# A change to a kernel

A Trainium2 kernel in raw Bass. Each change is traced through the code before it is run; then its result is given, and at the end why.

## The inputs

From the reference program:

~~~python
D_MODEL = 1024
BATCH = 1
SEQ = 256
DEPTH = 2
GRID_W = 64
CTX_LEN = 256
N_MIXERS = 4
Q_BLOCK = 128
ROPE_THETA = 10000.0
NORM_EPS = 1e-6
CONV_WIDTH = 31
CONV_PAD = CONV_WIDTH // 2
GQA_HEADS = 16
GQA_KV_HEADS = 4
GQA_GROUP = GQA_HEADS // GQA_KV_HEADS
GQA_HEAD_DIM = D_MODEL // GQA_HEADS
POOL_WINDOWS = (2, 4, 8, 16)
POOL_GROUP = D_MODEL // len(POOL_WINDOWS)
MLA_HEADS = 16
MLA_NOPE = 64
MLA_ROPE = 32
MLA_V = 64
MLA_QK = MLA_NOPE + MLA_ROPE
MLA_Q_LORA = 768
MLA_KV_LORA = 256
D_FF = 4 * D_MODEL
N_CONV = (DEPTH + 3) // N_MIXERS
N_GQA = (DEPTH + 2) // N_MIXERS
N_POOL = (DEPTH + 1) // N_MIXERS
N_MLA = DEPTH // N_MIXERS
MEM_LEN = 256
EPS = 1e-6
N_NORMS = 8
D_FF_2 = 2816
RW_HEADS = 8
RW_HEAD_DIM = 64
RW_WIDTH = RW_HEADS * RW_HEAD_DIM
RW_DECAY_RANK = 64
RW_AAA_RANK = 64
RW_GATE_RANK = 128
RW_LN_EPS = 64e-5
RW_SIZES = (RW_WIDTH, RW_WIDTH, RW_WIDTH, RW_DECAY_RANK, RW_AAA_RANK, RW_GATE_RANK)
RT_HEADS = 4
RT_KEY_DIM = 128
RT_VAL_DIM = 128
def setup_inputs(seed=0):
    out = dict(first_inputs(seed))
    for name, value in second_inputs(seed + 1).items():
        if name != "x":
            out[name + "_2"] = value
    return out
def setup_inputs(seed=0):
    import zlib
    import numpy as np
    out = dict(_drawn_inputs(seed))
    spreads = {}
    factors = {'conv_b_dw': 3.282,
     'conv_ln_b': 5.32,
     'gqa_q_norm': 8.0,
     'gqa_k_norm': 8.0,
     'rw_ln_g_2': 4.845,
     'rw_ln_b_2': 4.373,
     'rt_gn_g_2': 3.887,
     'rt_gn_b_2': 3.958,
     'dsa_q_norm_g_2': 6.167,
     'dsa_kv_norm_g_2': 8.0,
     'sc_conv_b_2': 48.675}
    for name, (base, spread) in spreads.items():
        noise = np.random.default_rng([zlib.crc32(name.encode()), seed]).standard_normal(out[name].shape)
        drawn = base * np.exp(spread * noise) if base else spread * noise
        out[name] = __import__('jax').numpy.asarray(drawn.astype(out[name].dtype))
    for name, factor in factors.items():
        out[name] = (out[name] * factor).astype(out[name].dtype)
    return out
~~~

## The kernel

This version passes the check below. Parts that the changes do not touch are left out, as marked.

~~~python
from contextlib import ExitStack, contextmanager
import numpy as np
import concourse.bass as bass
from concourse import mybir
F32 = mybir.dt.float32
F32R = mybir.dt.float32r
ACT = mybir.ActivationFunctionType
ALU = mybir.AluOpType
AX = mybir.AxisListType.X
P = 128
T = 256
D = 1024
KT = D // P
# ... lines 14 to 21 left out
TAPS = 31
PAD = TAPS // 2
# ... lines 24 to 36 stand in the diff
RW_LEVELS = 6
TOPK = 64
# ... lines 39 to 41 left out
VECTORS = (
    [("c", 16), ("b_mod", 96), ("norm1", 16), ("norm2", 16), ("dw", TAPS * KT), ("dw_b", KT), ("ln_g", KT),
# ... lines 44 to 50 left out
def columns(table):
    at, n = {}, 0
    for name, width in table:
        at[name] = (n, width)
        n += width
# ... lines 56 to 74 stand in the diff
    c = {"ident": np.eye(P, dtype=f), "ones": np.ones((P, P), f)}
    c["blk"] = (p[:, None] // 64 == p[None, :] // 64).astype(f)
    def rotation(half):
        m = np.zeros((P, P), f)
        for i in range(P):
            first = i % (2 * half) < half
# ... lines 81 to 113 left out
    return np.ascontiguousarray(np.concatenate([c[n].astype(f) for n, _ in CONSTS], 1))
def k_panels(w):
    n = w.shape[1] // P
    return w.reshape(KT, P, n, P).transpose(2, 1, 0, 3).reshape(n, P, D)
# ... lines 118 to 120 left out
def head_columns():
    heads = [8 * n + 4 * x + i for n in range(2) for i in range(4) for x in range(2)]
    return np.concatenate([np.arange(64 * h, 64 * h + 64) for h in heads])
def row_panels(w):
    return w.reshape(-1, P, D)
def weight_stream(a):
    out = []
    def add(*panels):
# ... lines 129 to 147 stand in the diff
        gate, up = (k_panels(a[n][layer, which]) for n in ("ffn_w_gate_2", "ffn_w_up_2"))
        down = row_panels(a["ffn_w_down_2"][layer, which])
        add(gate[0:1], up[0:1], np.stack([gate[1:], up[1:], down[:-1]], 1), down[-1:])
    def memory(layer):
        return np.concatenate([k_panels(a["xa_wk_2"][layer]), k_panels(a["xa_wv_2"][layer])])
# ... lines 153 to 179 left out
def vector_columns(a):
# ... lines 181 to 191 left out
    }
    return np.ascontiguousarray(np.concatenate([v[n] for n, _ in VECTORS], 1))
# ... lines 194 to 200 stand in the diff
    def step(self, ins, name=None):
        self.n += 1
        if name is not None:
            self.plan[self.key, name] = self.n
    def base(self, name):
        self.plan[self.key, name] = self.n
# ... lines 207 to 212 left out
def build(nc, const, vec, xs, mem, weights, out, plan):
    with ExitStack() as ctx:
        def sb(name, *shape, dt=F32):
            return ctx.enter_context(nc.sbuf_tensor(name, [P, *shape], dt))
        def sem(name):
            return ctx.enter_context(nc.semaphore(name))
# ... lines 219 to 229 left out
        MOD = sb("MOD", 96, 2)
# ... lines 231 to 233 left out
        with ExitStack() as convolution:
            HID = convolution.enter_context(nc.sbuf_tensor("HID", [P, 11, 2, 2 * T], F32R))
            CH = convolution.enter_context(nc.sbuf_tensor("CH", [P, 2, KT, 2 * T], F32R))
        arena = sb("arena", 22528)
        ps = ctx.enter_context(nc.psum_tensor("ps", [P, 8, 512], F32))
# ... lines 239 to 244 left out
        pe_done, act_done, dve_done, pool_done = (sem(f"{k}_done") for k in ("pe", "act", "dve", "pool"))
        sems = {"pe": pe_done, "act": act_done, "dve": dve_done, "pool": pool_done, "native": natives_done,
                "split": splits_used}
        def at(key, name):
            return plan.get((key, name), 1)
# ... lines 250 to 256 left out
        def v(name, i=0, n=1):
            start, _ = VEC_AT[name]
            return vecs[:, start + i:start + i + n]
        def area(at, *shape):
            n = int(np.prod(shape))
            assert at + n <= 22528, (at, shape)
            ap = arena[:, at:at + n]
            if len(shape) == 2:
                ap = ap.rearrange("p (a b) -> p a b", a=shape[0])
            if len(shape) == 3:
                ap = ap.rearrange("p (a b c) -> p a b c", a=shape[0], b=shape[1])
            return ap
# ... lines 269 to 276 left out
        TILE_STEPS = {1: (3, 1), 2: (5, 2)}
# ... lines 278 to 281 left out
        LAT = slice(T, 2 * T)
        ACC = lambda k: ps[:, 4 + k // 2, (k % 2) * T:(k % 2 + 1) * T]
# ... lines 284 to 297 stand in the diff
        SGT, SUT = area(1024, 2, T), area(1536, 2, T)
        KQ = area(0, 8, 2 * T)
# ... lines 300 to 302 left out
        ROT = area(8192, 2, 2 * T)
        KQR = area(9216, 2, 2 * T)
# ... lines 305 to 311 stand in the diff
        AS = area(13312, 64, 4)
        Y = area(0, KT, T)
# ... lines 314 to 316 left out
        half_gain = lambda half: lambda k: HG[:, half, k:k + 1]
# ... lines 318 to 366 left out
        def _(sp):
# ... lines 368 to 383 left out
        def _(pe):
            s = Steps("pe", pe, plan)
            panels, natives = [0], [0]
            sections = []
            def panel(i=None, back=0):
# ... lines 389 to 413 left out
            splits = [0]
            def split_panel(i=None):
# ... lines 416 to 418 left out
                pe.wait_ge(lowers_ready, splits[0] if i is None else splits[0] + i * TURN)
# ... lines 420 to 445 left out
            def split_section(tag, size):
                plan["panel", tag], plan["split", tag] = panels[0], splits[0]
                sections.append((panels[0], size))
            def split_tile(dst, name, first=True, halves=lambda half, k: HS2[:, half, k, :]):
                w = split_panel()
                for k in range(KT):
                    ins = three_products(dst, w, slice(k * P, (k + 1) * P), halves(0, k), halves(1, k),
                                         first and k == 0, k == KT - 1)
                ins.then_inc(splits_used, 1)
                plan["split", name] = splits[0]
            def hidden_loop(tag, tiles, kinds):
# ... lines 457 to 461 left out
                def up(t, i=None):
# ... lines 463 to 495 left out
                for t in range(2 + n * body, tiles):
                    up(t)
                    plan["split", tag + ".last_up"] = splits[0]
                    down(t - 1)
                down(tiles - 1)
                plan["split", tag + ".last"] = splits[0]
            def mod_panel(g, q):
                k, right = q // 2, q % 2
# ... lines 504 to 511 stand in the diff
                                    stop=(k == KT - 1), skip_group_check=True)
                used(ins, f"mod{g}")
            def mod_turned(g):
                pe.wait_ge(act_done, at("act", f"mod_row{g}"))
# ... lines 516 to 522 stand in the diff
                    pe.wait_ge(*(after("act", f"{tag}sq{k}") if k else after("dve", f"{tag}_fold")))
# ... lines 524 to 534 left out
            for q in range(6, GROUP_PANELS):
                mod_panel(0, q)
# ... lines 537 to 544 stand in the diff
                if j >= 2:
                    pe.wait_ge(dve_done, at("dve", f"glu{j - 2}"))
                else:
                    pe.wait_ge(act_done, at("act", "n0rms"))
# ... lines 549 to 562 stand in the diff
                pe.wait_ge(act_done, at("act", f"diag{n}"))
# ... lines 564 to 595 stand in the diff
            for j in range(2, KT):
                if j >= 4:
# ... lines 598 to 604 stand in the diff
                    first_two((ps[:, 0, :], ps[:, 1, :]), (True, True), "mlp0", conv_halves)
                if p < 2:
                    continue
                if p >= 4:
# ... lines 609 to 620 stand in the diff
                pe.wait_ge(act_done, at("act", "n2rms"))
                s.step(pe.matmul(ps[:, 2 + u % 2, :], blk, SQ[:, u % 2, :], start=True, stop=True).then_inc(pe_done, 1), f"kq_sum{u}")
            def query_sums(u):
                pe.wait_ge(act_done, at("act", f"kq_sq{u}"))
                pe.wait_ge(act_done, at("act", "kq_rms0"))
                pick = blk.rearrange("p (x c) -> p x c", x=2)[:, :, 0]
# ... lines 627 to 644 left out
            def value_rows(n):
                w = split_panel()
                for k in range(4 * n, 4 * n + 4):
                    cut = slice(k % 4 * T, k % 4 * T + T)
                    for t in range(4):
                        x = [CH[:, half, k, t * P:(t + 1) * P] for half in range(2)]
                        dst = ps[:, 4 + t // 2, (t % 2) * T:(t % 2 + 1) * T]
                        pe.matmul(dst, x[0], w[0][:, cut], start=(k == 0 and t % 2 == 0), stop=False, skip_group_check=True)
                        pe.matmul(dst, x[0], w[1][:, cut], start=False, stop=False, skip_group_check=True)
# ... lines 654 to 668 stand in the diff
            kq_rotated(2)
# ... lines 670 to 766 left out
            def row_products(tag, tiles, src, wait, first=0, last=None):
# ... lines 768 to 776 left out
            def out_tiles(tag, wait):
                order = [*range(4, KT), *range(4)]
# ... lines 779 to 1209 left out
        def _(act):
# ... lines 1211 to 1220 left out
            def rms(tag, width, n, eps=eps6):
                act.wait_ge(pe_done, at("pe", tag + "sum"))
                s.step(act.activation(RS[:, 0, 0:width], ps[:, 2, 0:width], ACT.Sqrt, bias=eps, scale=1.0 / n).then_inc(act_done, 1),
                       tag + "rms")
            def mod_norm(tag, layer, which, segs, wait, last, shift=True, square=True, before=None):
                t0, t1 = min(segs) * T, (max(segs) + 1) * T
                if last:
                    act.wait_ge(*after(*last))
# ... lines 1229 to 1231 left out
                for k in range(KT if shift else 0):
                    for g in segs:
                        act.wait_ge(dve_done, at("dve", f"{tag}g{k}_{g}"))
                        m = layer * 48 + 24 * which + k
                        ins = act.activation(H[:, k, g * T:(g + 1) * T], H[:, k, g * T:(g + 1) * T], ACT.Identity,
                                             bias=MOD[:, m, g:g + 1])
                        s.step(ins.then_inc(act_done, 1), f"{tag}h{k}" if g == segs[-1] else None)
            def upper(tag, n, i=None):
                split = at("split", tag) + n
                panel = SPLIT_AT[split] if split < len(SPLIT_AT) else at("panel", tag) + n
                value = 16 * (panel // RING + 1)
                act.wait_ge(full[panel % RING], value if i is None else value + i * 16 * (TURN // RING))
# ... lines 1244 to 1246 left out
                act.copy(WS[:, split % HALVES, 0, :], ring[:, panel % RING, :]).then_inc(uppers_ready, 1)
# ... lines 1248 to 1253 left out
            def input_uppers(tag, src, wait, free, bias=None):
# ... lines 1255 to 1299 left out
                if nxt:
                    uppers(nxt, kinds - 1, 2)
# ... lines 1302 to 1309 stand in the diff
            act.wait_ge(inputs_in[0], 16)
            act.wait_ge(inputs_in[2], 16)
            squares("n0", lambda k: X[:, k, :], lambda k: H[:, k, :], KT)
            rms("n0", 2 * T, D)
            mod_row(0)
            uppers("pw1", 0, 2)
# ... lines 1316 to 1324 left out
            for j in range(KT):
                uppers("pw1", 2 * j + 3, min(2 * j + 5, 2 * KT))
                act.wait_ge(splits_used, at("split", f"pw1_{j}_1"))
                if j >= 2:
                    act.wait_ge(dve_done, at("dve", f"glu{j - 2}"))
# ... lines 1330 to 1332 left out
            taps = matrix_taps()
            def diagonals(first, last):
                for n in range(first, last):
                    tap, j = taps[n]
                    if n >= DIAGS:
                        act.wait_ge(pe_done, at("pe", f"tap{n - DIAGS}"))
                    for half in range(2):
                        w = DWS[:, half, tap * KT + j:tap * KT + j + 1].bitcast(F32)
                        s.step(act.activation(DIAG[:, n % DIAGS, half, :], ident, ACT.Identity, scale=w).then_inc(act_done, 1), f"diag{n}")
            s.step(act.copy(DWS[:, 0, :], v("dw", 0, TAPS * KT)).then_inc(act_done, 1), "dw_u")
            for j in range(CONV_TILES, KT):
                act.wait_ge(dve_done, at("dve", f"glu{j}"))
# ... lines 1345 to 1365 stand in the diff
                       f"ln_h{k}")
                act.wait_ge(act_done, s.n)
                s.step(act.copy(CH[:, 0, k, :], H[:, k, :]).then_inc(act_done, 1), f"pw2_u{k}")
# ... lines 1369 to 1379 left out
            for k in range(KT):
                for g in range(2):
                    part = slice(g * T, (g + 1) * T)
                    act.wait_ge(dve_done, at("dve", f"n1g{k}_{g}"))
                    s.step(act.activation(CH[:, 0, k, part], H[:, k, part], ACT.Identity, bias=mlp_shift(0, g)(k)).then_inc(act_done, 1),
# ... lines 1385 to 1388 left out
            for p, (kind, t) in enumerate(MLP0):
                if kind == "up":
                    act.wait_ge(splits_used, at("split", "mlp0") + max(p + 1, 2))
# ... lines 1392 to 1394 left out
                if p + HALVES < len(MLP0):
                    upper("mlp0", p + HALVES)
                elif p < len(MLP0) - 1:
# ... lines 1398 to 1403 stand in the diff
            for k in range(KT):
                for g in range(2):
                    part = slice(g * T, (g + 1) * T)
# ... lines 1407 to 1412 stand in the diff
                       f"kq_rms{u}")
# ... lines 1414 to 1418 left out
            for u in range(UNITS):
# ... lines 1420 to 1426 left out
                s.step(act.activation(KQ[:, u, :], got, ACT.Identity, scale=v("gqa_q") if u >= KEYS else 1.0).then_inc(act_done, 1), f"kq_raw{u}")
# ... lines 1428 to 1439 left out
            s.step(act.activation(QR, ps[:, 2, 0:32], ACT.Sqrt, bias=eps6, scale=1.0 / 64).then_inc(act_done, 1), "q_rms")
            act.wait_ge(splits_used, at("split", "gv"))
            for q in range(2):
                s.step(act.copy(GV[:, 2 * q:2 * q + 2, :], ps[:, 4 + q, :].rearrange("p (t c) -> p t c", t=2)).then_inc(act_done, 1), "gv")
            act.wait_ge(pe_done, at("pe", "memsum"))
            s.step(act.activation(RS[:, 0, 0:T], ps[:, 3, 0:T], ACT.Sqrt, bias=eps6, scale=1.0 / D).then_inc(act_done, 1), "memrms")
# ... lines 1446 to 1457 left out
            def pt(tag, units, w):
# ... lines 1459 to 1462 left out
                s.step(act.copy(PT[:, w % 2, 0:L], ps[:, 4 + w % 2, 0:L]).then_inc(act_done, 1), f"{tag}_pt{w}")
            n_pairs = len(GQA_PAIRS)
            for p in range(n_pairs + 3):
                w = p - 2
                if 0 <= w < n_pairs:
# ... lines 1468 to 1470 left out
                    for x in range(2):
                        s.step(act.copy(PT2[:, w % 2, x, :], ps[:, 4 + x, :]).then_inc(act_done, 1), f"gqa_pt{w}")
# ... lines 1473 to 1482 left out
            for b in range(4):
                act.wait_ge(dve_done, at("dve", f"gqa_o{4 * b + 3}"))
                s.step(act.copy(HS2[:, 0, 2 * b:2 * b + 2, :], GO[:, 2 * b:2 * b + 2, :]).then_inc(act_done, 1), f"go_high{b}")
# ... lines 1486 to 1492 left out
            def scaled(tag, k):
                s.step(act.activation(TMP[:, k, :], ACC(k), ACT.Identity, scale=POST_GAIN[tag](k)).then_inc(act_done, 1), f"{tag}_s{k}")
# ... lines 1495 to 1518 left out
            def pre_norm(tag, gain, wait, first=False):
                for k in range(KT):
                    act.wait_ge(*after(*wait(k)))
                    s.step(act.activation(HS2[:, 0, k, :], XL(k), ACT.Identity, scale=gain(k)).then_inc(act_done, 1), f"{tag}_u{k}")
# ... lines 1523 to 1536 left out
            def memory_out(tag, i, bank):
                if i < 2:
                    evacuate(f"{tag}_kv{i}", "native", XK[:, 2 * i:2 * i + 2, :], ps[:, bank, :].rearrange("p (x t) -> p x t", x=2))
                else:
                    half = slice((2 * i - 4) * P, (2 * i - 2) * P)
                    evacuate(f"{tag}_kv{i}", "native", XV[:, :, half].rearrange("p t (x c) -> p t x c", x=2),
                             ps[:, bank, :].rearrange("p (x t c) -> p t x c", x=2, t=2))
            def xattn(tag, which, wait, nxt):
                for k in range(KT):
                    act.wait_ge(*after(*wait(k)))
                    s.step(act.activation(XG[:, k, :], XL(k), ACT.Identity, scale=gain_of(which - 1)(k)).then_inc(act_done, 1), f"{tag}_g{k}")
# ... lines 1548 to 1560 left out
            def group_roots(tag, rr, n, eps):
                for q in range(2):
                    act.wait_ge(pe_done, at("pe", f"{tag}_var{q}"))
                    s.step(act.activation(rr[:, q, :], ps[:, 2 + q, :], ACT.Sqrt, bias=eps, scale=1.0 / n).then_inc(act_done, 1), f"{tag}_rms{q}")
# ... lines 1565 to 1591 left out
            for m in range(4):
                s.step(act.activation(LW[:, m * T:(m + 1) * T], ps[:, m // 2, (m % 2) * T:(m % 2 + 1) * T], ACT.Sigmoid,
                                      bias=v("w0", m)).then_inc(act_done, 1))
# ... lines 1595 to 1667 left out
            for q in range(2):
                s.step(act.copy(DQ[:, 2 * q:2 * q + 2, :], ps[:, q, :].rearrange("p (m t) -> p m t", m=2)).then_inc(act_done, 1), "ds_q")
# ... lines 1670 to 1681 left out
            for q in range(2):
                s.step(act.copy(Y[:, 2 * q:2 * q + 2, :], ps[:, q, :].rearrange("p (m t) -> p m t", m=2)).then_inc(act_done, 1), f"yc{q}")
            act.wait_ge(dve_done, at("dve", "yd3"))
            s.step(act.copy(YU[:, 4:KT, :], Y[:, 4:KT, :]).then_inc(act_done, 1), "y_high1")
            act.wait_ge(act_done, at("act", "yc1"))
            s.step(act.copy(YU[:, 0:4, :], Y[:, 0:4, :]).then_inc(act_done, 1), "y_high0")
# ... lines 1688 to 1693 left out
        def _(dve):
            s = Steps("dve", dve, plan)
            mod = lambda layer, which, k, g: MOD[:, layer * 48 + which * 8 + k, g:g + 1]
            def gain_shift(n, layer, gain, which):
                sc = MOD[:, layer * 48 + which * 8:layer * 48 + which * 8 + 8, :]
                s.step(dve.scalar_tensor_tensor(out=GS[:, n, :, :], in0=sc, scalar=1.0,
                                                in1=gain.unsqueeze(2).to_broadcast([P, KT, 2]),
                                                op0=ALU.add, op1=ALU.mult).then_inc(dve_done, 1))
# ... lines 1702 to 1705 left out
            def mod_norm(tag, n, segs):
                t0 = min(segs) * T
                invert(tag, len(segs) * T)
                for k in range(KT):
                    for g in segs:
                        s.step(dve.scalar_tensor_tensor(
                            out=H[:, k, g * T:(g + 1) * T], in0=X[:, k, g * T:(g + 1) * T],
                            scalar=GS[:, n, k, g:g + 1], in1=RS[:, 0, g * T - t0:(g + 1) * T - t0],
                            op0=ALU.mult, op1=ALU.mult).then_inc(dve_done, 1), f"{tag}g{k}_{g}")
            def lower(tag, n, i=None):
                split = at("split", tag) + n
                panel = SPLIT_AT[split] if split < len(SPLIT_AT) else at("panel", tag) + n
# ... lines 1718 to 1751 left out
            def hidden_dve(tag, tiles, kinds, nxt=None, held_x=None):
# ... lines 1753 to 1755 left out
                steps, _ = TILE_STEPS[kinds]
                body = TURN // per
                def step_(t, i=None):
                    held = range(after_up(t, kinds) + HALVES, after_up(t + 1, kinds) + HALVES)
                    held = [n for n in held if n < per * tiles]
                    first = t == 0 and i is None
# ... lines 1762 to 1765 left out
                    if kinds == 2:
                        up = q0 + after_up(t, kinds) + 1
                        dve.wait_ge(splits_used, up if i is None else up + i * TURN)
# ... lines 1769 to 1813 left out
            for n, which in enumerate((1, 7, 9, 15)):
                s.step(dve.tensor_scalar(HG[:, n, :], v("norm_g", which * 8, 8), 0.5, None, ALU.mult).then_inc(dve_done, 1), "half_gains")
            def mod_add(g):
                dve.wait_ge(pe_done, at("pe", f"mod_turned{g}"))
# ... lines 1818 to 1824 stand in the diff
            invert("n0", 2 * T)
            for k in range(KT):
                s.step(dve.tensor_tensor(H[:, k, :], X[:, k, :], RS[:, 0, :], ALU.mult).then_inc(dve_done, 1), f"n0_x{k}")
            mod_add(0)
            dve.wait_ge(dve_done, s.n)
            gain_shift(0, 0, v("norm1", 0, 8), 1)
# ... lines 1831 to 1833 left out
            for k in range(KT):
                for g in range(2):
                    part = slice(g * T, (g + 1) * T)
                    s.step(dve.tensor_scalar(CV[:, k, part], H[:, k, part], GS[:, 0, k, g:g + 1], mod(0, 0, k, g), ALU.mult,
# ... lines 1838 to 1840 left out
                s.step(dve.tensor_tensor(CH[:, 1, k, :], CV[:, k, :], CH[:, 0, k, :].bitcast(F32), ALU.subtract).then_inc(dve_done, 1),
# ... lines 1842 to 1851 stand in the diff
                for tap, j in taps[first:done[0]]:
                    src = U[:, j, :, tap:tap + T]
                    w = v("dw", tap * KT + j)
                    if tap == 0:
                        dve.wait_ge(dve_done, at("dve", f"glu{j}"))
                        ins = dve.tensor_scalar(cv(j), src, w, v("dw_b", j), ALU.mult, ALU.add)
                    else:
                        dve.wait_ge(dve_done, at("dve", f"tap{tap - 1}_{j}"))
                        ins = dve.scalar_tensor_tensor(out=cv(j), in0=src, scalar=w, in1=cv(j), op0=ALU.mult, op1=ALU.add)
                    s.step(ins.then_inc(dve_done, 1), f"tap{tap}_{j}")
# ... lines 1862 to 1864 left out
            for j in range(KT):
# ... lines 1866 to 1870 left out
                s.step(dve.tensor_tensor(U[:, j, :, PAD:PAD + T],
                                         ps[:, 2 * (j % 2), :].rearrange("p (g t) -> p g t", g=2),
                                         SG[:, j % 2, :].rearrange("p (g t) -> p g t", g=2), ALU.mult).then_inc(dve_done, 1), f"glu{j}")
                if 1 <= j < KT - 1:
                    convolve(GATE_TAPS)
            dve.wait_ge(act_done, at("act", "dw_u"))
            s.step(dve.tensor_tensor(DWS[:, 1, :], v("dw", 0, TAPS * KT), DWS[:, 0, :].bitcast(F32), ALU.subtract).then_inc(dve_done, 1), "dw_l")
            for j in range(CONV_TILES, KT):
                dve.wait_ge(act_done, at("act", f"high{j}"))
# ... lines 1880 to 1888 stand in the diff
            for k in range(CONV_TILES + 1, KT):
                dve.wait_ge(act_done, at("act", f"conv{k}"))
            for k in range(KT):
                s.step(dve.tensor_tensor(CV[:, k, :], CV[:, k, :], RS[:, 1, :], ALU.subtract).then_inc(dve_done, 1), f"ln_c{k}")
            lowers("pw2", 0, 2)
            dve.wait_ge(act_done, at("act", "ln_rms"))
            s.step(dve.reciprocal(RS[:, 0, :], RS[:, 0, :]).then_inc(dve_done, 1))
# ... lines 1896 to 1907 stand in the diff
                s.step(dve.tensor_tensor(CH[:, 1, k, :], H[:, k, :], CH[:, 0, k, :].bitcast(F32),
                                         ALU.subtract).then_inc(dve_done, 1), f"pw2_l{k}")
            next_lower = lambda j: lower("pw2", j + HALVES) if j + HALVES < KT else lower("mlp0", j + HALVES - KT)
# ... lines 1911 to 1927 left out
            for p, (kind, t) in enumerate(MLP0):
                got = ps[:, TILE_BANK[p % 4], :]
                if kind == "up":
# ... lines 1931 to 1935 left out
                    s.step(dve.tensor_copy(HID[:, slot, 0, :], RELU2[:, t % 2, :]).then_inc(dve_done, 1))
                    dve.wait_ge(dve_done, s.n)
                    s.step(dve.tensor_tensor(HID[:, slot, 1, :], RELU2[:, t % 2, :], HID[:, slot, 0, :].bitcast(F32),
                                             ALU.subtract).then_inc(dve_done, 1), f"mlp0_h{t}")
                else:
                    dve.wait_ge(splits_used, at("split", "mlp0") + p + 1)
                    for g in range(2):
                        gated_add(got[:, g * T:(g + 1) * T], mod(0, 5, t % 8, g), t % 8, g, f"mlp0_x{t % 8}" if t >= 24 else None)
                    plan["dve", f"mlp0_e{p}"] = s.n
                if p + HALVES < len(MLP0):
                    lower("mlp0", p + HALVES)
                elif p < len(MLP0) - 1:
# ... lines 1948 to 1953 stand in the diff
                dve.wait_ge(act_done, at("act", f"gqa_u{k}"))
                for g in range(2):
                    part = slice(g * T, (g + 1) * T)
                    s.step(dve.scalar_tensor_tensor(out=CH[:, 1, k, part], in0=H[:, k, part], scalar=mod(1, 0, k, g),
# ... lines 1958 to 1966 left out
            def kq_rotated(w):
# ... lines 1968 to 1970 left out
                for half in range(2):
                    sin = c("gqa_sin")[:, half * T:(half + 1) * T] if w < KEYS else c("gqa_sin")[:, T:2 * T]
                    ins = dve.tensor_tensor(ROT[:, w % 2, half * T:(half + 1) * T], ps[:, 6 + w % 2, half * T:(half + 1) * T],
# ... lines 1974 to 1979 stand in the diff
            lower("gqa", 7)
            kq_rotated(0)
            lower("gqa", 8)
            kq_rotated(1)
            lowers("gqa", 9, 11)
# ... lines 1985 to 2068 left out
            for k in range(KT):
                if k < 6:
                    dve.wait_ge(pe_done, at("pe", f"mlp1.acc{k // 2}"))
                else:
                    dve.wait_ge(splits_used, at("split", "mlp1.last"))
# ... lines 2074 to 2446 left out
        def _(pool):
# ... lines 2448 to 2489 left out
    plan = {}
    for _ in range(2):
        nc = bacc.Bacc("TRN2", target_bir_lowering=False, num_devices=1)
        ins = [nc.dram_tensor(n, arrays[n].shape, F32, kind="ExternalInput").ap() for n in arrays]
# ... lines 2494 to 2496 left out
def kernel(**inputs):
# ... lines 2498 to 2500 left out
    nc, _ = make(bacc, arrays)
    y = run(nc, [arrays], core_ids=[0]).results[0]["y"]
    return np.ascontiguousarray(y.transpose(2, 1, 0)).reshape(1, T, D)
~~~

## The check

Each version is built for the chip and then run in the instruction-level simulator with its race detector on. The run must end, and the outputs must be finite and agree with the reference within bounds. A version can fail by a data race, a semaphore race, a deadlock, NaN or inf, wrong values, a read of memory that it has not written, or a refusal by the build. The simulator fills memory that was never written with NaN and refuses most reads of bytes that still belong to an earlier tile.

## Change 1, to the kernel above

~~~diff
--- before.py
+++ after.py
@@ -24,13 +24,15 @@
 CHUNK = 512
 MOD_GROUPS = 6
 GROUP_PANELS = 2 * KT
-PW1_TURNS = 2 * KT - 1
-MODS_AT = [5 * (n // 2) + 2 * (n % 2) for n in range(PW1_TURNS + 1)]
-PW1_PANELS = MODS_AT[PW1_TURNS]
-MOD_PAIRS = -(-(5 * GROUP_PANELS - PW1_PANELS) // 2)
-GATE_TAPS, LOWER_TAPS = 10, 5
-SHARED_TAPS = 12
-CONV_TILES = 6
+PW1_PAIRS, CONV_PAIRS, NORM_PAIRS = 8, 5, 3
+LN_PAIR = PW1_PAIRS + CONV_PAIRS
+N1_PAIR = LN_PAIR + NORM_PAIRS
+MLP_PAIR = N1_PAIR + NORM_PAIRS
+N2_PAIR = 5 * KT - NORM_PAIRS
+GATE_TAPS, LOWER_TAPS = 8, 4
+SHARED_TAPS = 10
+CONV_TILES = 5
+GQA_PANELS = 12
 DIAGS = 8
 SEG = T + 2 * PAD
 RW_C = 64
@@ -56,19 +58,23 @@
     return at, n
 VEC_AT, VEC_N = columns(VECTORS)
 CON_AT, CON_N = columns(CONSTS)
-def first_stream():
-    mods, splits = "m" * GROUP_PANELS, "s" * (2 * KT)
-    order = mods + splits[:4]
-    for n in range(2 * KT - 4):
-        order += "m" * (MODS_AT[n + 1] - MODS_AT[n]) + "s"
-    return order + "m" * (5 * GROUP_PANELS - MODS_AT[2 * KT - 4]) + "s" * KT
-FIRST = first_stream()
-NATIVE_AT = [n for n, kind in enumerate(FIRST) if kind == "m"]
-SPLIT_AT = [n for n, kind in enumerate(FIRST) if kind == "s"]
 MLP0 = []
 for quarter in range(4):
     MLP0 += [("up", t) for t in range(8 * quarter + (quarter > 0), min(8 * quarter + 9, 32))]
     MLP0 += [("down", 8 * quarter + j) for j in range(8)]
+MLP_MODS = {2 + 3 * n: MLP_PAIR + n for n in range(N2_PAIR - MLP_PAIR)}
+def first_stream():
+    order = "m" * GROUP_PANELS + "s" * 4
+    for n in range(2 * KT - 4):
+        order += "mm" * (n < PW1_PAIRS) + "s"
+    order += "mm" * CONV_PAIRS + "ss" + "mm" * 2 + "s" + "mm" * (NORM_PAIRS - 2) + "s" * (KT - 3)
+    order += "sss" + "mm" * NORM_PAIRS
+    for p in range(len(MLP0)):
+        order += "mm" * (p in MLP_MODS) + "s" * (p + 3 < len(MLP0))
+    return order + "sss" + "mm" * NORM_PAIRS + "s" * (GQA_PANELS - 3)
+FIRST = first_stream()
+NATIVE_AT = [n for n, kind in enumerate(FIRST) if kind == "m"]
+SPLIT_AT = [n for n, kind in enumerate(FIRST) if kind == "s"]
 def constant_arrays():
     f = np.float32
     p = np.arange(P)
@@ -129,19 +135,19 @@
         out.extend(np.asarray(x).reshape(-1, P, D) for x in panels)
     mod = iter(np.concatenate([group_panels(a["w_mod"][0]), group_panels(a["w_mod"][1])]))
     pw1 = k_panels(a["conv_w_pw1"][0])
-    split = iter(np.concatenate([np.stack([pw1[:KT], pw1[KT:]], 1).reshape(-1, P, D), k_panels(a["conv_w_pw2"][0])]))
+    w_up, w_down = k_panels(a["w_ff1"][0]), a["w_ff2"][0].reshape(4, D, D)
+    w_down = np.concatenate([k_panels(w_down[q]) for q in range(4)])
+    qkv = a["gqa_w_qkv"][0]
+    split = iter(np.concatenate([
+        np.stack([pw1[:KT], pw1[KT:]], 1).reshape(-1, P, D), k_panels(a["conv_w_pw2"][0]),
+        np.stack([(w_up if kind == "up" else w_down)[n] for kind, n in MLP0]),
+        k_panels(qkv[:, 1024:1280]), k_panels(qkv[:, head_columns()]),
+        qkv[:, 1280:1536].reshape(2, 4, P, 256).transpose(0, 2, 1, 3).reshape(2, P, D)]))
     for kind in FIRST:
         add(next(mod if kind == "m" else split))
-    w_up, w_down = k_panels(a["w_ff1"][0]), a["w_ff2"][0].reshape(4, D, D)
-    w_down = np.concatenate([k_panels(w_down[q]) for q in range(4)])
-    for kind, n in MLP0:
-        add((w_up if kind == "up" else w_down)[n])
     def mlp(layer):
         up, down = k_panels(a["w_ff1"][layer]), row_panels(a["w_ff2"][layer])
         add(up[0:1], np.stack([up[1:], down[:-1]], 1), down[-1:])
-    qkv = a["gqa_w_qkv"][0]
-    add(k_panels(qkv[:, 1024:1280]))
-    add(k_panels(qkv[:, head_columns()]), qkv[:, 1280:1536].reshape(2, 4, P, 256).transpose(0, 2, 1, 3).reshape(2, P, D))
     add(k_panels(a["gqa_w_o"][0][head_columns()]))
     mlp(1)
     def ffn(layer, which):
@@ -194,7 +200,7 @@
 def feature_major(x):
     return np.ascontiguousarray(np.asarray(x).reshape(T, KT, P).transpose(2, 1, 0))
 def matrix_taps():
-    return [(tap, j) for tap in range(TAPS) for j in range(CONV_TILES, KT) if j > CONV_TILES or tap >= SHARED_TAPS]
+    return [(tap, j) for j in range(CONV_TILES, KT) for tap in range(SHARED_TAPS if j == CONV_TILES else 0, TAPS)]
 class Steps:
     def __init__(self, key, eng, plan):
         self.key, self.eng, self.plan, self.n = key, eng, plan, 0
@@ -284,14 +290,17 @@
         U = area(0, KT, 2, SEG)
         CV = area(4608, KT, 2 * T)
         SG = area(8704, 2, 2 * T)
-        ROWS = area(9728, 2, CHUNK)
-        SCP = area(19456, KT, 32)
+        ROWS = lambda g: area(21760, CHUNK) if g >= 3 else area(9728 + CHUNK * (g % 2), CHUNK)
+        SCP = area(21504, KT, 32)
         chunk = CH[:, :, :, :].rearrange("p a k t -> p (a k t)")
-        UC = chunk[:, 0:4 * 2 * SEG].rearrange("p (j a g t) -> p j a g t", j=2, a=2, g=2)
-        DIAG = chunk[:, 2560:2560 + DIAGS * 2 * P].rearrange("p (n a c) -> p n a c", n=DIAGS, a=2)
-        DWS = chunk[:, 5120:5120 + 2 * TAPS * KT].rearrange("p (a n) -> p a n", a=2)
+        UC = chunk[:, 0:3 * 4 * SEG].rearrange("p (j a g t) -> p j a g t", j=3, a=2, g=2)
+        DIAG = chunk[:, 3440:3440 + DIAGS * 2 * P].rearrange("p (n a c) -> p n a c", n=DIAGS, a=2)
+        DWS = chunk[:, 5504:5504 + 2 * TAPS * KT].rearrange("p (a n) -> p a n", a=2)
+        ROW_AT, TURNED_AT, ADDED_AT = {15: 3, 39: 4}, {17: 3, 41: 4}, {18: 3, 42: 4}
+        TAP_BANK = lambda j: (4, 5, 1)[j - CONV_TILES]
+        LAST_TAP = {j: max(n for n, (_, tile) in enumerate(matrix_taps()) if tile == j) for j in range(CONV_TILES, KT)}
         RELU, RELU2 = area(19456, 2, 2 * T), area(20480, 2, 2 * T)
-        MOD_BANK = (6, 5, 6, 0, 6, 0)
+        MOD_BANK = (6, 5, 6, 5, 6, 5)
         TILE_BANK = (0, 1, 3, 4)
         PW2 = lambda j: ps[:, TILE_BANK[j % 4], :]
         HS, HT = area(0, 2, T), area(512, 2, T)
@@ -305,7 +314,6 @@
         QR, QS, QN = area(10240, 32), area(10272, 32), area(10304, 32)
         KQ_BANK = (0, 1, 4, 5, 0, 1)
         KEYS, UNITS = 2, 6
-        GQA_PANELS = 12
         PR = area(10240, 3, 2 * T)
         PT = area(11776, 2, 2 * T)
         SBI = area(12800, 2, T)
@@ -504,8 +512,6 @@
                 w = panel()
                 if g and q == 0 and MOD_BANK[g] in MOD_BANK[:g]:
                     pe.wait_ge(act_done, at("act", f"mod_row{g - 2}"))
-                if (g, q) == (3, 0):
-                    pe.wait_ge(dve_done, at("dve", f"glu{KT - 2}"))
                 for x in range(2):
                     rows = slice(32 * (2 * right + x), 32 * (2 * right + x) + 32)
                     ins = pe.matmul(ps[rows, MOD_BANK[g], :], SCP[:, k, :], w[:, x * CHUNK:(x + 1) * CHUNK], start=(k == 0),
@@ -516,7 +522,7 @@
                 pick = ident.rearrange("p (c x) -> p c x", c=4)[:, :, 0:2]
                 for m in range(4):
                     dst = ps[:, 7, 32 * g + 8 * m:32 * g + 8 * m + 8].rearrange("p (c x) -> p c x", c=4)
-                    ins = pe.matmul(dst, ROWS[:, g % 2, m * P:(m + 1) * P], pick, start=True, stop=True)
+                    ins = pe.matmul(dst, ROWS(g)[:, m * P:(m + 1) * P], pick, start=True, stop=True)
                 s.step(ins.then_inc(pe_done, 1), f"mod_turned{g}")
             def folded_sums(tag, t0=0):
                 for k in (0, KT - 2, KT - 1):
@@ -537,8 +543,8 @@
             mod_turned(0)
             conv_halves = lambda half, k: CH[:, half, k, :]
             rest = [(g, q) for g in range(1, MOD_GROUPS) for q in range(GROUP_PANELS)]
-            def mod_panels(first, last):
-                for g, q in rest[first:last]:
+            def mod_pairs(first, count=1):
+                for g, q in rest[2 * first:2 * (first + count)]:
                     mod_panel(g, q)
             plan["panel", "pw1"], plan["split", "pw1"] = panels[0], splits[0]
             for j in range(KT):
@@ -549,14 +555,14 @@
                 if j == 0:
                     first_two((ps[:, 0, :], ps[:, 1, :]), (True, True), "pw1", conv_halves)
                     plan["split", "pw1_0_1"] = splits[0]
-                    mod_panels(0, MODS_AT[1])
+                    mod_pairs(0)
                     continue
                 for q in range(2):
                     split_tile(ps[:, 2 * (j % 2) + q, :], f"pw1_{j}_{q}", True, conv_halves)
                     if (j, q) == (5, 1):
                         mod_turned(1)
-                    n = 2 * j + q - 1
-                    mod_panels(MODS_AT[n], MODS_AT[n + 1])
+                    if 2 * j + q - 1 < PW1_PAIRS:
+                        mod_pairs(2 * j + q - 1)
             taps = matrix_taps()
             def diagonal_tap(n):
                 tap, j = taps[n]
@@ -564,32 +570,31 @@
                 first = tap == (SHARED_TAPS if j == CONV_TILES else 0)
                 if first:
                     pe.wait_ge(dve_done, at("dve", f"rest{j}"))
-                dst = ps[:, 4 + j - CONV_TILES, :].rearrange("p (g t) -> p g t", g=2)
+                dst = ps[:, TAP_BANK(j), :].rearrange("p (g t) -> p g t", g=2)
                 x = [UC[:, j - CONV_TILES, half, :, tap:tap + T] for half in range(2)]
                 w = DIAG[:, n % DIAGS, :, :]
                 pe.matmul(dst, w[:, 0, :], x[0], start=first, stop=False, skip_group_check=True)
                 pe.matmul(dst, w[:, 0, :], x[1], start=False, stop=False, skip_group_check=True)
                 ins = pe.matmul(dst, w[:, 1, :], x[0], start=False, stop=(tap == TAPS - 1), skip_group_check=True)
                 s.step(ins.then_inc(pe_done, 1), f"tap{n}")
-            order = [*range(CONV_TILES - 2), CONV_TILES + 1, CONV_TILES - 2, CONV_TILES - 1, CONV_TILES]
-            sums_at = {6: order[0:2], 16: order[2:4], MOD_PAIRS: order[4:]}
+            order = [0, 1, 2, 3, CONV_TILES + 1, CONV_TILES + 2, CONV_TILES - 1, CONV_TILES]
+            sums_at = {LAST_TAP[CONV_TILES] + 10: order[0:2], len(taps) - 9: order[2:5], len(taps): order[5:]}
             def mean_sums(n):
                 for k in sums_at.get(n, ()):
                     pe.wait_ge(*after("dve" if k <= CONV_TILES else "act", f"conv{k}"))
                     ins = pe.matmul(ps[:, 3, :], ones, CV[:, k, :], start=(k == order[0]), stop=(k == order[-1]), skip_group_check=True)
                     if k == order[-1]:
                         s.step(ins.then_inc(pe_done, 1), "ln_mean")
-            taps_by = lambda n: len(taps) * max(n - 2, 0) // (MOD_PAIRS - 2)
-            for n in range(MOD_PAIRS):
-                mod_panels(PW1_PANELS + 2 * n, PW1_PANELS + 2 * n + 2)
-                for i in range(taps_by(n), taps_by(n + 1)):
-                    diagonal_tap(i)
-                if n % 8 == 2:
-                    mod_turned(2 + n // 8)
+            pairs_at = {0: (PW1_PAIRS, 2), 20: (PW1_PAIRS + 2, 1), 40: (PW1_PAIRS + 3, 1), 60: (PW1_PAIRS + 4, 1)}
+            for n in range(len(taps)):
+                if n in pairs_at:
+                    mod_pairs(*pairs_at[n])
+                diagonal_tap(n)
                 mean_sums(n)
-            mod_turned(MOD_GROUPS - 1)
-            mean_sums(MOD_PAIRS)
+            mean_sums(len(taps))
             column_sums(ps[:, 2, :], lambda k: H[:, k, :], KT, "ln_var", wait=("act", "ln_sq"))
+            mod_pairs(LN_PAIR, NORM_PAIRS)
+            mod_turned(2)
             plan["panel", "pw2"], plan["split", "pw2"] = panels[0], splits[0]
             first_two((ps[:, 0, :], ps[:, 1, :]), (True, True), "pw2", conv_halves)
             plan["split", "pw2_0"], plan["split", "pw2_1"] = splits[0], splits[0]
@@ -598,7 +603,8 @@
                     pe.wait_ge(dve_done, at("dve", f"pw2_{j - 4}"))
                 split_tile(PW2(j), f"pw2_{j}", True, conv_halves)
             folded_sums("n1")
-            split_section("mlp0", len(MLP0))
+            mod_pairs(N1_PAIR, NORM_PAIRS)
+            plan["panel", "mlp0"], plan["split", "mlp0"] = panels[0], splits[0]
             for p, (kind, t) in enumerate(MLP0):
                 dst = ps[:, TILE_BANK[p % 4], :]
                 if p == 1:
@@ -609,12 +615,17 @@
                     pe.wait_ge(dve_done, at("dve", f"mlp0_e{p - 4}"))
                 if kind == "up":
                     split_tile(dst, f"mlp0_{p}", True, conv_halves)
-                    continue
-                first, j = t - t % 8, t % 8
-                if j == 0:
-                    pe.wait_ge(dve_done, at("dve", f"mlp0_h{first + 7}"))
-                split_tile(dst, f"mlp0_{p}", True, lambda half, k: HID[:, (first + k) % 11, half, :])
+                else:
+                    first, j = t - t % 8, t % 8
+                    if j == 0:
+                        pe.wait_ge(dve_done, at("dve", f"mlp0_h{first + 7}"))
+                    split_tile(dst, f"mlp0_{p}", True, lambda half, k: HID[:, (first + k) % 11, half, :])
+                if p in MLP_MODS:
+                    mod_pairs(MLP_MODS[p])
+                if p in TURNED_AT:
+                    mod_turned(TURNED_AT[p])
             folded_sums("n2")
+            mod_pairs(N2_PAIR, NORM_PAIRS)
             pe.wait_ge(inputs_in[4], 16)
             def key_sum(u):
                 pe.wait_ge(act_done, at("act", f"kq_sq{u}"))
@@ -654,15 +665,17 @@
                         ins = pe.matmul(dst, x[1], w[0][:, cut], start=False, stop=(k == KT - 1), skip_group_check=True)
                 ins.then_inc(splits_used, 1)
                 plan["split", "gv"] = splits[0]
-            split_section("gqa", GQA_PANELS)
+            plan["panel", "gqa"], plan["split", "gqa"] = panels[0], splits[0]
             first_two((ps[:, 0, :], ps[:, 1, :]), (True, True), "gqa", conv_halves)
             plan["split", "kq0"], plan["split", "kq1"] = splits[0], splits[0]
             queries(2)
+            mod_turned(5)
             queries(3)
             query_sums(2)
             kq_rotated(0)
             queries(4)
             query_sums(3)
+            pe.wait_ge(dve_done, at("dve", "mod5"))
             kq_rotated(1)
             queries(5)
             query_sums(4)
@@ -1302,8 +1315,8 @@
             def mod_row(g):
                 act.wait_ge(natives_done, at("native", f"mod{g}"))
                 if g >= 2:
-                    act.wait_ge(pe_done, at("pe", f"mod_turned{g - 2}"))
-                s.step(act.copy(ROWS[:, g % 2, :], ps[:, MOD_BANK[g], :]).then_inc(act_done, 1), f"mod_row{g}")
+                    act.wait_ge(pe_done, at("pe", f"mod_turned{g - 1 if g >= 4 else g - 2}"))
+                s.step(act.copy(ROWS(g), ps[:, MOD_BANK[g], :]).then_inc(act_done, 1), f"mod_row{g}")
             act.wait_ge(inputs_in[1], 16)
             act.wait_ge(pool_done, at("pool", "silu_pad"))
             s.step(act.activation(SCP[:, :, 0:2], v("c", 0, 16).rearrange("p (k g) -> p k g", g=2), ACT.Silu).then_inc(act_done, 1), "silu_c")
@@ -1345,21 +1358,19 @@
                 s.step(act.copy(UC[:, j - CONV_TILES, 0, :, :], U[:, j, :, :]).then_inc(act_done, 1), f"high{j}")
             act.wait_ge(dve_done, at("dve", "dw_l"))
             built = 0
-            for g in range(2, MOD_GROUPS):
-                lead = min(len(taps) * (8 * (g - 2) + 1) // MOD_PAIRS + 4, len(taps))
+            for j in range(CONV_TILES + 1, KT):
+                lead = min(LAST_TAP[j] + 5, len(taps))
                 diagonals(built, lead)
                 built = lead
-                mod_row(g)
-            diagonals(built, len(taps))
-            for j in range(CONV_TILES + 1, KT):
-                act.wait_ge(pe_done, at("pe", f"tap{len(taps) - 1}"))
-                s.step(act.activation(CV[:, j, :], ps[:, 4 + j - CONV_TILES, :], ACT.Identity, bias=v("dw_b", j)).then_inc(act_done, 1), f"conv{j}")
+                act.wait_ge(pe_done, at("pe", f"tap{LAST_TAP[j]}"))
+                s.step(act.activation(CV[:, j, :], ps[:, TAP_BANK(j), :], ACT.Identity, bias=v("dw_b", j)).then_inc(act_done, 1), f"conv{j}")
             uppers("pw2", 0, 2)
             squares("ln_", lambda k: CV[:, k, :], lambda k: H[:, k, :], KT, ("dve", "ln_c{}"))
             act.wait_ge(pe_done, at("pe", "ln_var"))
             s.step(act.activation(RS[:, 0, :], ps[:, 2, :], ACT.Sqrt, bias=eps6, scale=1.0 / D).then_inc(act_done, 1), "ln_rms")
             act.activation(small[:, 1:2], eps6, ACT.Silu)
             upper("pw2", 2)
+            mod_row(2)
             for k in range(KT):
                 act.wait_ge(dve_done, at("dve", f"ln_n{k}"))
                 s.step(act.activation(H[:, k, :], CV[:, k, :], ACT.Silu, bias=v("ln_b", k), scale=v("ln_g", k)).then_inc(act_done, 1),
@@ -1398,6 +1409,8 @@
                     upper("gqa", p + HALVES - len(MLP0))
                 if kind == "down" and t > 24:
                     last_square(t - 25)
+                if p in ROW_AT:
+                    mod_row(ROW_AT[p])
             last_square(KT - 1)
             upper("gqa", 2)
             rms("n2", 2 * T, D)
@@ -1407,6 +1420,7 @@
                     act.wait_ge(dve_done, at("dve", f"n2g{k}_{g}"))
                     s.step(act.activation(CH[:, 0, k, part], H[:, k, part], ACT.Identity, bias=MOD[:, 48 + k, g:g + 1]).then_inc(act_done, 1),
                            f"gqa_u{k}")
+            mod_row(5)
             def kq_rms(u):
                 act.wait_ge(pe_done, at("pe", f"kq_sum{u}"))
                 s.step(act.activation(KQR[:, u % 2, :], ps[:, 2 + u % 2, :], ACT.Sqrt, bias=eps6, scale=1.0 / 64).then_inc(act_done, 1),
@@ -1818,7 +1832,7 @@
                 turned = ps[:, 7, 32 * g:32 * g + 32].rearrange("p (m c x) -> p c m x", m=4, c=4)
                 bias = v("b_mod", 16 * g, 16).rearrange("p (c m) -> p c m", c=4).unsqueeze(3).to_broadcast([P, 4, 4, 2])
                 s.step(dve.tensor_tensor(MOD[:, 16 * g:16 * g + 16, :].rearrange("p (c m) x -> p c m x", c=4), turned, bias,
-                                         ALU.add).then_inc(dve_done, 1))
+                                         ALU.add).then_inc(dve_done, 1), f"mod{g}")
             for b in range(4):
                 dve.wait_ge(act_done, at("act", f"n0sq{2 * b + 1}"))
                 s.step(dve.tensor_tensor(H[:, 2 * b, :], H[:, 2 * b, :], H[:, 2 * b + 1, :], ALU.add).then_inc(dve_done, 1), f"n0_add{b}")
@@ -1842,10 +1856,10 @@
                        f"pw1_l{k}")
             lower("pw1", 2)
             cv = lambda j: CV[:, j, :].rearrange("p (g t) -> p g t", g=2)
-            taps = [(tap, j) for j0 in range(0, CONV_TILES, 2) for tap in range(TAPS) for j in (j0, j0 + 1)]
-            taps[-2 * SHARED_TAPS:] = [(tap, j) for tap in range(SHARED_TAPS) for j in (CONV_TILES - 2, CONV_TILES - 1, CONV_TILES)]
-            shift = TAPS - SHARED_TAPS
-            taps[-3 * SHARED_TAPS:] = [(tap + shift * (j < CONV_TILES), j) for tap, j in taps[-3 * SHARED_TAPS:]]
+            alone = TAPS - SHARED_TAPS
+            taps = [(tap, j) for tap in range(TAPS) for j in (0, 1)]
+            taps += [(tap, j) for tap in range(TAPS) for j in (2, 3, 4) if j < 4 or tap < alone]
+            taps += [(tap + alone * (j < CONV_TILES), j) for tap in range(SHARED_TAPS) for j in (CONV_TILES - 1, CONV_TILES)]
             done = [0]
             def convolve(count):
                 first, done[0] = done[0], min(done[0] + count, len(taps))
@@ -1880,9 +1894,9 @@
                 s.step(dve.tensor_tensor(UC[:, j - CONV_TILES, 1, :, :], U[:, j, :, :], UC[:, j - CONV_TILES, 0, :, :].bitcast(F32),
                                          ALU.subtract).then_inc(dve_done, 1), f"rest{j}")
             convolve(len(taps))
-            dve.wait_ge(pe_done, at("pe", f"tap{len(matrix_taps()) - 1}"))
+            dve.wait_ge(pe_done, at("pe", f"tap{LAST_TAP[CONV_TILES]}"))
             dve.wait_ge(dve_done, s.n)
-            s.step(dve.tensor_tensor(CV[:, CONV_TILES, :], CV[:, CONV_TILES, :], ps[:, 4, :], ALU.add).then_inc(dve_done, 1), f"conv{CONV_TILES}")
+            s.step(dve.tensor_tensor(CV[:, CONV_TILES, :], CV[:, CONV_TILES, :], ps[:, TAP_BANK(CONV_TILES), :], ALU.add).then_inc(dve_done, 1), f"conv{CONV_TILES}")
             dve.wait_ge(pe_done, at("pe", "ln_mean"))
             s.step(dve.tensor_scalar(RS[:, 1, :], ps[:, 3, :], 1.0 / D, None, ALU.mult).then_inc(dve_done, 1))
             dve.wait_ge(dve_done, s.n)
@@ -1896,12 +1910,10 @@
             dve.wait_ge(dve_done, s.n)
             for k in range(KT):
                 s.step(dve.tensor_tensor(CV[:, k, :], CV[:, k, :], RS[:, 0, :], ALU.mult).then_inc(dve_done, 1), f"ln_n{k}")
-            for g in range(1, MOD_GROUPS):
-                mod_add(g)
+            mod_add(1)
+            mod_add(2)
             dve.wait_ge(dve_done, s.n)
             gain_shift(1, 0, v("norm2", 0, 8), 4)
-            gain_shift(2, 1, v("norm1", 8, 8), 1)
-            gain_shift(3, 1, v("norm2", 8, 8), 4)
             lower("pw2", 2)
             for k in range(KT):
                 dve.wait_ge(act_done, at("act", f"pw2_u{k}"))
@@ -1948,6 +1960,11 @@
                     lower("gqa", p + HALVES - len(MLP0))
                 if kind == "down" and 26 <= t < 31:
                     fold_square("n2", t - 25)
+                if p in ADDED_AT:
+                    mod_add(ADDED_AT[p])
+                    if ADDED_AT[p] == 3:
+                        dve.wait_ge(dve_done, s.n)
+                        gain_shift(2, 1, v("norm1", 8, 8), 1)
             lower("gqa", 2)
             mod_norm("n2", 2, (0, 1))
             for k in range(KT):
@@ -1974,6 +1991,9 @@
                                             sin, ALU.mult)
                     s.step(ins.then_inc(dve_done, 1), f"kq_sin{w}" if half else None)
             lowers("gqa", 3, 5)
+            mod_add(5)
+            dve.wait_ge(dve_done, s.n)
+            gain_shift(3, 1, v("norm2", 8, 8), 4)
             key_norm(0)
             lowers("gqa", 5, 7)
             key_norm(1)
~~~

### Trace

1. Hunks in order.
- Constants: pair counts, `CONV_TILES` 6→5, `SHARED_TAPS` 10, `GQA_PANELS` moved up.
- `first_stream`, `weight_stream`: mod panels spread through pw2, mlp0 and gqa.
- `matrix_taps`: tile-major order.
- Layout: `ROWS(g)`, `SCP` at 21504, three-tile `UC`, `DIAG`, `DWS`, `TAP_BANK` (4,5,1), `MOD_BANK` (6,5,6,5,6,5).
- PE: the `glu6` wait removed, `mod_pairs`, a new tap loop, mods inside pw2, mlp0 and gqa, `split_section` removed twice, a wait on `mod5`.
- ACT: `mod_row` waits and positions, evacuation per tile.
- DVE: the name `mod{g}`, tap list, `LAST_TAP`, moved `mod_add` and `gain_shift`.

2. Stream counts. LN_PAIR=13, N1_PAIR=16, MLP_PAIR=19, N2_PAIR=37. `MLP_MODS` has 18 keys, p=2,5,…,53, giving pairs 19..36. Pairs: 8+5+3+3+18+3=40, the 80 panels of groups 1–5. Splits: 4+12, then 2+1+5=8, then 3+61=64, then 3+9=12, matching the concatenation.

3. Can the ring block on a mismatch? PE pw1 takes pairs 0..7 at n=0..7 (j=4,q=1 gives n=8, none). In the stream pair n precedes split n+4, and PE needs it after split n+1. After convolution the stream is ss, two pairs, s, one pair. ACT runs `uppers("pw2",0,2)`, `upper("pw2",2)`, then `mod_row(2)`, which needs pair 15; that pair follows the third s, which is already copied. In mlp0 pair p stands before split p+3, whose upper is issued in trip p after PE's progress, given the offset 3. `RING`, `HALVES` and the ring-release lines are left out.

4. Layout. SEG=286. `UC` takes 3·4·286=3432 ≤ 3440; `DIAG` 3440..5488; `DWS` 5504..6000 of 8192. Arena: `RELU2` ends at 21504, `SCP` 21504..21760, `ROWS(3..5)` 21760..22272 ≤ 22528. `SCP` therefore leaves `RELU` and survives mlp0. Other areas in 21504..22272 are in lines left out. `ROWS(2)` at 9728 lies past `SG`, which ends at 9728.

5. Taps. PE: tile 5 has 21 taps (0..20), tile 6 21..51, tile 7 52..82; LAST_TAP = 20, 51, 82. DVE: 62 for tiles 0,1; tiles 2,3 in full and tile 4 taps 0..20; then tile 4 taps 21..30 interleaved with tile 5 taps 0..9. Every tap appears once, and each tap's predecessor comes earlier in the list.

6. ACT diagonals. j=6: lead=56; `diag55` waits on `tap47`, then `conv6` waits on `tap51`, which needs only `diag51`. j=7: lead=83, built 56..82. PE sums: n=30 needs DVE `conv0`, `conv1`; n=74 takes 2, 3, 6; n=83 takes 7, 4, 5. DVE `conv5` waits on `tap20`. DVE reaches these through `convolve`, without needing later PE work. No cycle forms. The lines naming `conv0..4` are left out.

7. Tap banks against pw1 and mods. Bank 1 for tile 7: last written by pw1 j=6, q=1, read by ACT's gate before `glu6`; the first tap waits on `rest7`, which follows `glu6` on `dve_done`. Bank 5 for tile 6: group 1 used it, pairs 0..7; `mod_turned(1)` at (5,1) waits on `mod_row1`, ahead of tap 21 on PE. Group 2 (pairs 8..15) sits in bank 6 and waits on `mod_row0`. `start=first` clears only the tap's own bank, so the open group in bank 6 is untouched. Group 3 (pair 16 on) enters bank 5 after `ln_var`, which waits on ACT squares counted after `conv6`. pw2's `first_two` rewrites bank 1 after the same ACT wait, later than `conv7`. The removed `glu6` wait guarded bank 0, which no group uses now.

8. Banks in mlp0. `TILE_BANK` is 0,1,3,4; mods use 5, 6, 7. Group 3 ends with pair 23, p=14; ROW_AT 15, TURNED_AT 17, ADDED_AT 18. Group 4 begins with pair 24 at p=17, waits on `mod_row2`, ends with pair 31, p=38; then 39, 41, 42. Group 5 begins with pair 32 at p=41, waits on `mod_row3`, ends after `folded_sums("n2")`. `ROWS` reuse: `mod_row4` waits on `mod_turned3`, `mod_row5` on `mod_turned4`. These close.

9. Bank 7: does PE's turn of group g meet DVE's read of an earlier group? The Trainium skill, "PSUM — Partial Sum Buffer", states that two engines on one bank × quadrant collide even at disjoint columns. `mod_turned(2)` writes before pw2; DVE runs `mod_add(1)` and then `mod_add(2)`. `mod_add(1)` waits only on `pe_done ≥ mod_turned1`. It follows DVE's wait on `ln_rms`, which orders it after PE's `ln_var` and nothing later. PE's `mod_turned(2)` comes after `ln_var` and `mod_pairs(13,3)`, and waits on ACT `mod_row2`.

10. What does `mod_row2` carry? ACT order: `ln_rms`, `upper("pw2", 2)`, `mod_row(2)`, then the waits on `ln_n{k}`. ACT's last wait on `dve_done` before it is `ln_c{k}` in `squares`, earlier than `mod_add(1)`. So PE's write to `ps[:, 7, 64:96]` is not after DVE's read of `ps[:, 7, 32:64]`. In the other direction, DVE's read has seen PE only up to `ln_var`. Between `ln_rms` and `mod_add(1)` DVE has the reciprocal, `dve.wait_ge(dve_done, s.n)` and the `ln_n` products, all visible, with no PE wait. Before the change `mod_turned(5)` preceded `ln_mean`, which DVE waited on, so every write came before every read. That order is gone.

11. Could an unseen line order them? `upper` has lines 1244–1246 left out; the slot it fills was last used in pw1, long before. `mod_turned` is printed whole: one wait, four matmuls over all 128 partitions. `panel()` waits on the ring's DMAs, which need no DVE work as late as `mod_add(1)`. A PE write and a DVE read on bank 7, all quadrants, are unordered; the bytes are disjoint, the bank is shared.

12. Later turns. `mod_turned(3)` at p=17 follows PE's waits on `mlp0_e{p-4}`, after `mod_add(2)`. `mod_turned(4)` at p=41 follows `mod_add(3)` at p=18 likewise. `mod_add(3)` waits on `mod_turned3`, and no other PE write meets bank 7 there. `mod_turned(5)` follows `gqa` inputs from DVE, after `mod_add(4)`. `kq_rotated(1)` writes bank 7 behind the new `mod5` wait.

13. Bank 5 in gqa: `queries(3)` writes `KQ_BANK[3]`=5 after `mod_turned(5)`, which waits on `mod_row5`. `mod_row5` follows the `gqa_u` copies and needs pair 39, issued earlier on PE.

14. Values. GS[2] uses layer 1 which=1, MOD 56..63, group 3; shift MOD 48..55 is group 3 too. GS[1] uses 32..39 and the gate 40..47, group 2. GS[3] uses 80..87, group 5, behind `dve.wait_ge(dve_done, s.n)`. The pw2 gate 16..23 is group 1, added before use.

15. Removed `split_section` drops two `sections` entries; their use is left out. `lower` and `upper` now find those panels through `SPLIT_AT`.

16. Weighing. Counts, layout and values close. The remaining fault is step 10: `mod_turned(2)` writing bank 7 while `mod_add(1)` reads it, with no semaphore path either way. It would be missed only by a detector that tracks bytes and not banks. The forecast is a PSUM bank conflict.

Verdict before the run: it fails with a data race (chance of passing: 40 in 100).

### Result

The version failed with a data race.

~~~text
PsumBankConflict: PSUM bank conflict (core 0): PE WRITE(ps) and the earlier DVE READ(ps) both use PSUM bank 7, partitions 0-31, and nothing orders them: the earlier instruction is DVE instruction #258 and engine PE is only synchronized with DVE instructions through #248.
Prior Instruction I-16598 : DVE TensorTensor wait:S[pe_done]>=3 out=[dt.float32@MOD_set+32:[[192, 128], [1, 32]]] in=[dt.float32@ps_set+3616:[[4096, 128], [2, 4], [8, 4], [1, 2]], dt.float32@vecs_set+32:[[623, 128], [1, 16], [0, 2]]] op=AluOpType.add  update:S[dve_done]++1
Current Instruction I-2888 :  PE Matmult wait:S[act_done]>=218 out=[dt.float32@ps_set+3648:[[4096, 128], [1, 8]]] in=[dt.float32@con_set:[[4292, 128], [32, 4], [1, 2]], dt.float32@arena_set+9728:[[22528, 128], [1, 128]]] start_tensor_calc=True stop_tensor_calc=True tile_size=(128, 128) tile_position=(0, 0) 
~~~

## Trying a fix

Steps 9 to 11 found it: DVE #258 is `mod_add(1)`, reading from 3616 = 7·512+32; the PE matmul at 3648 is `mod_turned(2)`. PE knows DVE through #248, `ln_c7`; reciprocal and eight `ln_n` products lie between. PE needs a wait on `mod1`.

~~~diff
--- before.py
+++ after.py
@@ -595,4 +595,5 @@
             column_sums(ps[:, 2, :], lambda k: H[:, k, :], KT, "ln_var", wait=("act", "ln_sq"))
             mod_pairs(LN_PAIR, NORM_PAIRS)
+            pe.wait_ge(dve_done, at("dve", "mod1"))
             mod_turned(2)
             plan["panel", "pw2"], plan["split", "pw2"] = panels[0], splits[0]
~~~

The wait puts `mod_turned(2)` after DVE's read in `mod_add(1)`; `mod_add(2)` already waits on the turn. No cycle forms: `mod_add(1)` needs `mod_turned1` and, through `ln_rms`, `ln_var`, both earlier on PE. Turns 3, 4 and 5 are ordered by `mlp0_e` waits and gqa inputs. No count or space changes. The remaining risk is a later fault in mlp0, gqa or left-out uses of the moved areas, which the first stop hid. Chance of passing: 72 in 100.

The patched version passed the check.

The patched version passed the check; it was not run on a chip. The patch cures the fault: the wait gives up the overlap of `mod_turned(2)` with the `ln_n` products and the read. The first cause's "through #248, `ln_c7`" is a guess at left-out lines: `lowers("pw2", 0, 2)` stands between `ln_c7` and the reciprocal, so #248 is likely its last instruction.

## Why change 1 failed

The deciding rule comes from the Trainium skill, "PSUM — Partial Sum Buffer": accesses of two engines to one bank × quadrant must be ordered, even when their columns are disjoint.

In the original kernel every turn preceded the last `mean_sums` on PE, and DVE waited on `ln_mean` before `mod_add(1)`.

A chip would be harmed where the two accesses overlap in time: the same page reports a `PSUM_COLLISION` error, status 1004, and mostly wrong data for the reader (not run).

The trace in hindsight. The forecast before the first run was right. Steps 9 to 11 decided it, naming the pair that the message reports. One clause is too wide: step 10's "every write came before every read" holds for the reads of groups 1 to 5 only, because `mod_add(0)` reads bank 7 before `mod_turned(1)` writes it.

The result settles step 16's doubt: the detector tracks banks. It also settles step 11's: the left-out lines do not order the pair.

Steps 3, 4, 6 and 15 rested on left-out lines and said so. Step 13 (`queries`) and step 14's pw2 gate did without saying so. The patched version leaves those places unchanged and passed, so no second fault was hidden behind the first in this check.

To carry over. When a change moves PE writes or DVE reads of a PSUM bank that several groups share by column, list every write and read of that bank in the new order. Find a semaphore path for each pair of different engines, since disjoint columns give no protection.
